# A change to a kernel

A Trainium2 kernel in raw Bass. Each change is traced through the code before it is run; then its result is given, and at the end why.

## The inputs

From the reference program:

~~~python
D_MODEL = 1024
BATCH = 1
SEQ = 512
DEPTH = 2
GRID_W = 64
CTX_LEN = 256
EXPAND = 2
D_INNER = EXPAND * D_MODEL
HG_HEAD_DIM = 128
HG_HEADS = D_INNER // HG_HEAD_DIM
HG_STREAMS = 5
FT_GROUPS = 8
FT_GROUP_DIM = D_INNER // FT_GROUPS
CHUNK = 64
N_MIXERS = 2
N_HGRN = (DEPTH + 1) // 2
N_FOURIER = DEPTH // 2
EPS = 1e-6
DEPTH_2 = 1
N_META = 16
D_RNN = 1024
N_RNN_HEADS = 4
RNN_HEAD_DIM = D_RNN // N_RNN_HEADS
RNN_CONV_WIDTH = 4
RG_LRU_C = 8.0
D_CONV = 1024
CONV_WIDTH = 31
D_FF = 2816
FFN_RESIDUAL_WEIGHT = 0.5
IN_SIZES = (D_RNN, D_RNN, D_CONV, D_CONV, D_MODEL, D_MODEL)
IN_TOTAL = sum(IN_SIZES)
IN_SPLITS = tuple(int(v) for v in np.cumsum(IN_SIZES)[:-1])
_drawn_inputs = setup_inputs
def setup_inputs(seed=0):
    out = dict(first_inputs(seed))
    for name, value in second_inputs(seed + 1).items():
        if name != "x":
            out[name + "_2"] = value
    return out
def setup_inputs(seed=0):
    import zlib
    import numpy as np
    out = dict(_drawn_inputs(seed))
    spreads = {}
    factors = {'ctx': 7.924,
     'c_ctx': 8.0,
     'ada_b': 4.779,
     'norm_g': 3.14,
     'hg_lb_logits': 6.511,
     'hg_norm_g': 4.358,
     'ffn1_norm_2': 6.461,
     'mix_norm_2': 6.388,
     'b_in_2': 9.824,
     'rnn_conv_b_2': 12.127,
     'rg_b_a_2': 61.123,
     'rg_b_x_2': 49.451,
     'conv_dw_b_2': 64.0,
     'conv_ln_g_2': 61.368,
     'conv_ln_b_2': 200.0,
     'conv_b_proj_2': 200.0,
     'ffn2_norm_2': 21.987,
     'final_norm_2': 21.067}
    for name, (base, spread) in spreads.items():
        noise = np.random.default_rng([zlib.crc32(name.encode()), seed]).standard_normal(out[name].shape)
        drawn = base * np.exp(spread * noise) if base else spread * noise
        out[name] = __import__('jax').numpy.asarray(drawn.astype(out[name].dtype))
    for name, factor in factors.items():
        out[name] = (out[name] * factor).astype(out[name].dtype)
    return out
~~~

## The kernel

This version passes the check below. Parts that the changes do not touch are left out, as marked.

~~~python
from contextlib import ExitStack
import numpy as np
import concourse.bass as bass
from concourse import mybir
F32 = mybir.dt.float32
F32R = mybir.dt.float32r
I32 = mybir.dt.int32
ALU = mybir.AluOpType
ACT = mybir.ActivationFunctionType
ds = bass.ds
P = 128
D = 1024
KD = D // P
E = 2048
HEADS = E // P
T = 512
TT = T // P
TC = 256
# ... lines 19 to 21 left out
GROUPS = 8
META = 16
TM = META + T
HALF = TM // 2
# ... lines 26 to 31 left out
EPS = 1e-6
# ... lines 33 to 40 left out
VEC = {}
_at = 0
for _n, _s in _sizes:
    VEC[_n] = _at
    _at += _s
NVEC = _at
PER = {"head": 25 + 2 * (KD - 1), "mix": 74}
WIDE = (0, 1, 2, 3, 4, 5, 7, 8, 10, 11, 12, 13)
RG_A, RG_X = 6, 9
ORDER = ((0, 1, 2, 3, 4), (1, 0, 5, 4, 3))
class Own:
    def __init__(self, eng, sem):
        self.eng, self.sem, self.base, self.i, self.per, self.n = eng, sem, 0, 0, 0, 0
    def mark(self, instruction):
        instruction.then_inc(self.sem, 1)
        self.n += 1
    def wait(self, lag=0):
        self.eng.wait_ge(self.sem, self.i * self.per + self.base + self.n - lag)
    def link(self, instruction):
        self.mark(instruction)
        self.wait()
    def enter(self, i, per):
        self.base += self.n
        self.n, self.i, self.per = 0, i, per
    def leave(self, trips):
        assert self.n == self.per, f"{self.sem.name}: {self.n} signals an iteration, not {self.per}"
        self.base += trips * self.per
        self.n, self.i, self.per = 0, 0, 0
class Region:
    def __init__(self, nc, start):
        self.nc, self.at, self.start = nc, start, start
    def take(self, name, shape, dt=F32):
        size = int(np.prod(shape[1:])) * 4
        tensor = self.nc.alloc_sbuf_tensor_at(name, shape, dt, offset=self.at)
        self.at += (size + 31) // 32 * 32
        return tensor
    def over(self):
        return Region(self.nc, self.at)
# ... lines 79 to 87 left out
    (wide, _), (step, m) = a.ap
    return bass.AP(a.tensor, a.offset, [[wide, P], [b.offset - a.offset, 2], [step, m], [0, n]])
def halves(ap):
    return ap.rearrange("p (a b) -> p a b", a=2)
def program(nc, wts, ada_in, gate_in, x_in, ctx_in, meta_in, vec_in, mask_in, ident_in, dft_in, chan_in, out):
    nblocks = wts.shape[0]
    with ExitStack() as top:
        def sem(name):
            return top.enter_context(nc.semaphore(name))
# ... lines 97 to 100 left out
        vec = g.take("vec", [P, NVEC])
        ones_d = g.take("ones_d", [P, P])
        ones_h = g.take("ones_h", [P, P])
        ident = g.take("ident", [P, P])
# ... lines 105 to 110 stand in the diff
        gates = g.take("gates", [P, 16, 2])
        scale = g.take("scale", [P, 3, KD])
# ... lines 113 to 115 left out
        r = g.over()
# ... lines 117 to 146 left out
        ada_raw = (r_tail.take("ada_raw0", [P, 4, BLK]), h_tail.take("ada_raw1", [P, 12, BLK]))
        ada_row = r_tail.take("ada_row", [2, 4, T])
# ... lines 149 to 159 stand in the diff
        u_hi, u_lo = f.take("u_hi", [P, 2, T], F32R), f.take("u_lo", [P, 2, T], F32R)
        p_hi, p_lo = f.take("p_hi", [P, 2, T], F32R), f.take("p_lo", [P, 2, T], F32R)
        o_sb, yf, yg = f.take("o_sb", [P, 256]), f.take("yf", [P, T]), f.take("yg", [P, T])
# ... lines 163 to 174 stand in the diff
        mk = m.over()
        cv = mk.take("cv", [P, KD, T])
# ... lines 177 to 183 left out
        pp, odd_taps = mk.take("pp", [P, 2, TM]), n2["tmp"][:, 1, 0:T]
        m = m.over()
        mg_hi, mg_lo = m.take("mg_hi", [P, KD, T], F32R), m.take("mg_lo", [P, KD, T], F32R)
        mt, centred_sq = m.take("mt", [P, 2, T]), m.take("centred_sq", [P, KD, T])
        m = b.over()
        fin = m.take("fin", [P, KD, T])
        ps = top.enter_context(nc.psum_tensor("ps", [P, 8, T], F32))
        w_loaded = [sem(f"w_loaded{s}") for s in range(2)]
# ... lines 192 to 198 stand in the diff
        ident_in_s = sem("ident_loaded")
        ADA_LOADS = [(ada_raw[0][:], 0, 4), (ada_raw[1][:, 0:4], 4, 8), (ada_raw[1][:, 4:8], 8, 12),
                     (ada_raw[1][:, 8:12], 12, 16)]
        ada_part = sem("ada_part")
        ada_loaded = [sem(f"ada_loaded{n}") for n in range(len(ADA_LOADS))]
        gate_loaded, gate_used = sem("gate_loaded"), sem("gate_used")
        consts_set = sem("consts_set")
        small = {e: sem(f"small_{e}") for e in ("act", "dve")}
        own_s = {e: sem(f"own_{e}") for e in ("act", "dve")}
        ada_done, ada_copied = sem("ada_done"), sem("ada_copied")
        acc_free = sem("acc_free")
        pe_scan, act_scan, dve_scan = sem("pe_scan"), sem("act_scan"), sem("dve_scan")
        PE_SCAN, ACT_SCAN, DVE_SCAN = 18, 7, 11
        gates_ready = sem("gates_ready")
        k_grown, k_woven = sem("k_grown"), sem("k_woven")
        y_ready, y_hi_ready = sem("y_ready"), sem("y_hi_ready")
        y_cut = sem("y_cut")
        z_taken = sem("z_taken")
        def residual_sems(tag):
            return {k: sem(f"{tag}_{k}") for k in ("res", "sq", "add")}
        def norm_sems(tag):
# ... lines 220 to 232 stand in the diff
        ln_pe, ln_act, ln_dve = sem("ln_pe"), sem("ln_act"), sem("ln_dve")
        ln_norm, ln_silu, ln_hi, ln_lo = [sem(f"ln_{n}") for n in ("norm", "silu", "hi", "lo")]
        conv_done = sem("conv_done")
        YA = {"res": sem("projection_read")}
        mg_sum, mg_hi_s, mg_lo_s = sem("mg_sum"), sem("mg_hi_done"), sem("mg_lo_done")
        def col(name, j, n=1):
            return vec[:, ds(VEC[name] + j, n)]
        def row(t, j):
            return t[:, j] if isinstance(j, int) else t[:, ds(j, 1)].rearrange("p a n -> p (a n)")
# ... lines 242 to 246 left out
            def enter(self, i, per):
                self.i, self.per = i, per
            def leave(self, trips):
                self.base += trips * self.per
                self.i = self.per = 0
            def slot(self, k):
                return k % 2, self.i * (self.per // 2) + (self.base // 2 + k // 2)
            def wait_done(self, eng, k):
                s, use = self.slot(k)
                eng.wait_ge(w_used[s], use + 2)
        block = top.enter_context(nc.Block())
        @block.sync
        def _(sp):
# ... lines 260 to 269 left out
        def _(pool):
# ... lines 271 to 273 left out
            with pool.Fori(0, HEADS) as i:
                pool.wait_ge(gate_used, i + 1)
                pool.dma_start(gate_raw[:], gate_in[ds(i, 1)].rearrange("a p n -> p (a n)")
                               ).then_inc(gate_loaded, 16)
            pool.wait_ge(w_used[1], 3 * HEADS + 1)
            pool.dma_start(x1[:], x_in).then_inc(x1_in_s, 16)
# ... lines 280 to 298 stand in the diff
                        last = nc.tensor.matmul(o, w, xp, start=start and n == 0,
                                                stop=stop and n == 2)
                return last
            def take(k):
                s, use = st.slot(k)
                pe.wait_ge(lo_ready[s], use + 2)
                return s
            def tiles(s, outs, xs, ks, start, stop, first=0):
                for n, k in enumerate(ks):
                    c = slice((first + n) * P, (first + n + 1) * P)
                    last = three(outs, w_hi[:, s, c], w_lo[:, s, c], *xs(k),
                                 start=start and n == 0, stop=stop and n == len(ks) - 1)
                return last
            def whole(hi, lo, a=0, b=T):
                return lambda k: ([hi[:, k, a:b]], [lo[:, k, a:b]])
            def halved(hi, lo):
                return lambda k: ([hi[:, k, 0:HALF], hi[:, k, HALF:TM]],
# ... lines 316 to 323 stand in the diff
                                                start=True, stop=True)
                else:
                    last = nc.tensor.matmul(ps[:, 6, 0:n], ones_d[:], src[:, 0:n], start=True, stop=True)
                last.then_inc(N["mean"], 1)
            def tile_cols(t):
                return slice(t * P, (t + 1) * P)
            pe.sem_inc(w_used[0], 1)
            pe.sem_inc(w_used[1], 1)
            pe.sem_inc(gate_used, 1)
# ... lines 333 to 352 left out
            def as_cut(N, xs, earlier=0):
                def of(k):
                    pe.wait_ge(N["lo"], k + 1 + earlier)
                    return xs(k)
                return of
            def pe_head(i, j):
                def free(k):
                    pe.wait_ge(acc_free, i * 6 + (k + 1))
                def begin_output(k, part):
                    xs = whole(y_hi, y_lo)
# ... lines 363 to 368 left out
                def project(k, part):
# ... lines 370 to 374 left out
                    if part == "a":
                        s = take(k)
                        free(k)
                        xs = whole(h_hi, h_lo)
                        tiles(s, [ps[:, a]], as_cut(N0, xs) if j is None and k == 0 else xs, range(4), True, False)
                    elif part == "b":
                        xs = whole(h_hi, h_lo)
# ... lines 382 to 385 left out
                    elif part == "c":
                        xs = whole(hc_hi, hc_lo, 0, TC)
# ... lines 388 to 481 left out
            def residual(R, trips, nb, xs, n, nk=KD, done=0):
                with pe.Fori(0, trips) as i:
                    st.enter(i, 2 * nb)
                    for a in range(2):
                        o = bank2(2 * a) if n == TM else [ps[:, 2 * a]]
                        for q in range(nb):
                            s = take(a * nb + q)
                            if q == 0:
                                pe.wait_ge(R["res"], i * 2 + (done + a + 1))
                            tiles(s, o, xs, range(q * KD, q * KD + nk), q == 0, q == nb - 1
                                  ).then_inc(w_used[s], 1)
                st.leave(trips)
# ... lines 494 to 496 left out
                tiles(s, [ps[:, k]], as_cut({"lo": y_cut}, whole(y_hi, y_lo)), range(8, 16), False, True
                      ).then_inc(w_used[s], 1)
# ... lines 499 to 501 left out
            def pe_group(i, j):
                def project(k):
# ... lines 504 to 507 left out
                    xs = whole(g_hi, g_lo)
# ... lines 509 to 544 left out
            with pe.Fori(0, GROUPS - 1) as j:
                st.enter(j, 4)
                pe_group(j + 1, j)
            st.leave(GROUPS - 1)
# ... lines 549 to 583 stand in the diff
                for k in range(14):
                    s = take(k)
                    if k in WIDE:
                        p_ = WIDE.index(k)
                        pe.wait_ge(mx_acc, i * 14 + 3 + (WIDE[p_ - 2] if p_ > 1 else WIDE[p_ - 2] - 14))
                        xs = halved(n_hi, n_lo) if k < 6 else whole(n_hi, n_lo, META, TM)
                        o = bank2(2 * (p_ % 2)) if k < 6 else [ps[:, 2 * (p_ % 2)]]
                        tiles(s, o, xs if k else as_cut(NMIX, xs), range(KD), True, True).then_inc(w_used[s], 1)
# ... lines 592 to 603 left out
            for k in range(KD):
                if k == KD - 1:
                    pe.wait_ge(conv_done, 1)
                last = nc.tensor.matmul(ps[:, 6], ones_d[:], cv[:, k], start=k == 0, stop=k == KD - 1)
            last.then_inc(ln_pe, 1)
            residual(YA, 1, 1, whole(a_hi, a_lo), T, done=4)
            for k in range(KD):
                pe.wait_ge(ln_act, k + 1)
                last = nc.tensor.matmul(ps[:, 7], ones_d[:], centred_sq[:, k], start=k == 0, stop=k == KD - 1)
            last.then_inc(ln_pe, 1)
            residual(YA, 1, 1, whole(a_hi, a_lo), T, done=6)
# ... lines 615 to 634 stand in the diff
                act.wait_ge(w_used[s], use + 1)
                run(w_hi[:, s], w_raw[:, s], ACT.Copy).then_inc(hi_ready[s], 1)
            def after(k):
                st.wait_done(act, k)
# ... lines 639 to 647 stand in the diff
                    run(hi(k), tmp(k), ACT.Identity, bias=shift(k)).then_inc(N["hi"], 1)
            def squares(R, src, sq):
                for k in range(KD):
                    if k:
                        act.wait_ge(R["add"], k)
                    run(sq, src(k), ACT.Square).then_inc(R["sq"], 1)
            def square_one(R, m_, src, sq, credit):
                act.wait_ge(R["res"], m_ + (1 + credit))
                act.wait_ge(R["add"], m_ + 2)
                run(sq, src, ACT.Square).then_inc(R["sq"], 1)
# ... lines 658 to 665 stand in the diff
            act.wait_ge(consts_set, 2)
            run(lbt[:, 1:3], lbt[:, 1:3], ACT.Exp).then_inc(small["act"], 1)
            act.wait_ge(consts_set, 3)
            run(rgc[:, 1], rgc[:, 0], ACT.Exp, scale=-1.0).then_inc(small["act"], 1)
            act.wait_ge(x_in_s, 16)
            squares(R0, lambda k: x0[:, k], st_sq[:])
            act.wait_ge(xc_in_s, 16)
            act.wait_ge(R0["add"], KD)
            squares(R0C, lambda k: xc[:, k], st_sq[:, 0:TC])
# ... lines 675 to 681 left out
            def act_head(i, j, f):
# ... lines 683 to 686 left out
                def stage(k):
# ... lines 688 to 691 left out
                    if k == 3:
                        s, _ = st.slot(5)
# ... lines 694 to 782 left out
            def residual(R, trips, nb, src, sq, sums, ahead=True, done=0):
                def one(i):
                    for a in range(2):
                        for q in range(nb):
                            if ahead or not isinstance(i, int):
                                after(a * nb + q)
                        if sums:
                            square_one(R, i * 2 + (a + done), src(i * 2 + (a + done)), sq, 2)
# ... lines 791 to 819 left out
            def act_group(i, j):
# ... lines 821 to 836 left out
                def hi(n, dst, src):
                    if j is not None:
                        pe(n)
                        run(dst, src, ACT.Copy).then_inc(act_ft, 1)
# ... lines 841 to 868 left out
            with act.Fori(0, GROUPS - 1) as j:
                st.enter(j, 4)
# ... lines 871 to 916 stand in the diff
                def out_of(k, dst, func, bias):
                    n = TM if k < 6 else T
                    b0 = 2 * (WIDE.index(k) % 2)
                    acc = ps[:, b0:b0 + 2, 0:HALF] if n == TM else ps[:, b0]
                    run(halves(dst) if n == TM else dst, acc, func, bias=bias).then_inc(mx_acc, 1)
                def heads_out(dst, bias):
                    for a in range(2):
                        last = run(halves(dst[:, a]), ps[:, 4 + 2 * a:6 + 2 * a, 0:HALF], ACT.Sigmoid,
                                   bias=col(bias, i * 2 + a))
# ... lines 926 to 990 left out
            for a in range(2):
                after(a)
                for k in range(4 * a, 4 * a + 4):
                    act.wait_ge(ln_norm, k + 1)
                    run(cv[:, k], cv[:, k], ACT.Silu, bias=col("ln_b", k)).then_inc(ln_silu, 1)
                    act.wait_ge(ln_silu, k + 1)
                    run(n_hi[:, k, 0:T], cv[:, k], ACT.Copy).then_inc(ln_hi, 1)
            st.leave(1)
            with act.Fori(0, KD // 2) as i:
                st.enter(i, 2)
                for a in range(2):
                    after(a)
# ... lines 1003 to 1027 stand in the diff
                tt(w_lo[:, s], w_raw[:, s], w_hi[:, s].bitcast(F32), ALU.subtract).then_inc(lo_ready[s], 1)
            def after(k):
                cut(k + 2)
            def sum_squares(R, n, acc, sq):
                for k in range(n):
                    dve.wait_ge(R["sq"], k + 1)
                    if k:
                        dve.wait_ge(R["add"], k)
                        tt(acc, acc, sq, ALU.add).then_inc(R["add"], 1)
                    else:
                        v.tensor_copy(acc, sq).then_inc(R["add"], 1)
            def norm_apply(N, src, gain, shift, tmp, rt_, hi, lo, inverted=False):
                if not inverted:
                    dve.wait_ge(N["root"], 1)
                    own.link(v.reciprocal(rt_, rt_))
                for k in range(KD + 1):
                    if k < KD:
                        if k > 1:
                            dve.wait_ge(N["lo"], k - 1)
                        stt(tmp(k), src(k), gain(k), rt_, ALU.mult, ALU.mult).then_inc(N["tmp"], 1)
                    if k:
                        dve.wait_ge(N["hi"], k)
                        stt(lo(k - 1), tmp(k - 1), shift(k - 1), hi(k - 1).bitcast(F32), ALU.add, ALU.subtract
                            ).then_inc(N["lo"], 1)
# ... lines 1052 to 1054 left out
            def add_square(R, m_, acc, sq):
                dve.wait_ge(R["sq"], m_ + 1)
                dve.wait_ge(R["add"], m_ + 1)
                tt(acc, acc, sq, ALU.add).then_inc(R["add"], 1)
            def close_sums(R, N, acc, sq):
                dve.wait_ge(R["sq"], KD + 1)
                dve.wait_ge(R["add"], KD + 1)
                tt(acc, acc, sq, ALU.add).then_inc(N["sum"], 1)
            for s in range(2):
                dve.sem_inc(lo_ready[s], 1)
            for R in (RC, RF, RM, RD1, RD2, *RP.values()):
                dve.sem_inc(R["res"], 2)
# ... lines 1067 to 1078 stand in the diff
            own.link(tt(lbt[:, 0], lb[:, 0], lb[:, 1], ALU.max))
            tt(lbt[:, 1:3], lb, lbt[:, 0:1].broadcast_to([P, 2, 2 * HEADS]), ALU.subtract).then_inc(consts_set, 1)
            lam = vec[:, VEC["lam"]:VEC["lam"] + KD]
            own.link(ts(rgc[:, 0], lam, -1.0, None, ALU.mult))
            tt(rgc[:, 0], rgc[:, 0], lam, ALU.max).then_inc(consts_set, 1)
            dve.wait_ge(small["act"], 2)
            own.link(tt(lbt[:, 3], lbt[:, 1], lbt[:, 2], ALU.add))
            own.link(v.reciprocal(lbt[:, 3], lbt[:, 3]))
            own.link(tt(lbt[:, 4], lbt[:, 1], lbt[:, 3], ALU.mult))
            own.mark(ts(lbt[:, 5], lbt[:, 4], -1.0, 1.0, ALU.mult, ALU.add))
            dve.wait_ge(small["act"], 3)
            z, w, w2, p_ = rgc[:, 1], rgc[:, 2], rgc[:, 3], rgc[:, 4]
# ... lines 1091 to 1104 left out
            dve.sem_inc(N0["sum"], 1)
            sum_squares(R0C, KD, st_sum[:, 1, 0:TC], st_sq[:, 0:TC])
            dve.wait_ge(R0C["add"], KD)
            dve.sem_inc(N0C["sum"], 1)
# ... lines 1109 to 1135 left out
            def dve_head(i, j, f):
# ... lines 1137 to 1143 left out
                def modulation():
# ... lines 1145 to 1150 left out
                    for n in range(KD):
                        for a, raw in enumerate((gate_raw[:], w_raw[:, s])):
                            src = raw[:, n * P:(n + 1) * P]
# ... lines 1154 to 1206 left out
                def passed(g_):
                    pe((12, 14, 16)[g_])
                    whole_tile = tree(LEVELS)
                    acc = ps[:, 4 + g_ % 2].rearrange("p (x c) -> p x c", c=P)
# ... lines 1211 to 1292 left out
            def residual(R, trips, nb, out_row, factor, n, sums, N=None, ahead=True, done=0):
                if sums and not done:
                    open_sums(R, *sums)
                def one(i, cuts):
                    for a in range(2):
                        for q in range(nb):
                            if cuts:
                                after(a * nb + q)
                        st.wait_done(dve, a * nb + nb - 1)
                        m_ = i * 2 + (a + done)
                        r_ = out_row(m_)
                        acc = ps[:, 2 * a:2 * a + 2, 0:HALF] if n == TM else ps[:, 2 * a]
                        r_ = halves(r_) if n == TM else r_
                        stt(r_, acc, factor(m_), r_, ALU.mult, ALU.add).then_inc(R["res"], 1)
                        if sums:
                            add_square(R, m_, *sums)
# ... lines 1309 to 1342 left out
            def dve_group(i, j):
                def lo(n, dst, src, hi):
                    if j is not None:
                        dve.wait_ge(act_ft, j * 8 + n)
                        tt(dst, src, hi.bitcast(F32), ALU.subtract).then_inc(dve_ft, 1)
# ... lines 1348 to 1377 left out
            with dve.Fori(0, GROUPS - 1) as j:
                st.enter(j, 4)
                own.enter(j, 2)
                dve_group(j + 1, j)
# ... lines 1382 to 1426 stand in the diff
            after(0)
            with dve.Fori(0, KD // 2) as i:
# ... lines 1429 to 1436 left out
                def tap(a, t):
                    dst = (row(cv, i * 2 + a), odd_taps)[t % 2]
                    src = vpad[:, META + t:META + t + T]
# ... lines 1440 to 1448 left out
                    if t == DW - 1:
                        own.wait()
                        dst = row(cv, i * 2 + a)
# ... lines 1452 to 1456 left out
                def product(a):
# ... lines 1458 to 1468 left out
                for t in range(RW):
                    for a in range(2):
                        src = xpad[:, a, t:t + TM]
# ... lines 1472 to 1528 left out
            def gated(i, a, done):
# ... lines 1530 to 1559 left out
            with dve.Fori(0, KD // 2) as i:
                st.enter(i, 2)
                for a in range(2):
# ... lines 1563 to 1565 left out
                    stt(mt[:, a], ps[:, 2 * a], col("cpb", m_), row(gate[:, 1], m_), ALU.add, ALU.mult
                        ).then_inc(YA["res"], 1)
                    dve.wait_ge(YA["res"], i * 2 + (a + KD + 3))
                    tt(mt[:, a], mt[:, a], row(gate[:, 0], m_), ALU.add).then_inc(mg_sum, 1)
# ... lines 1570 to 1580 stand in the diff
                stt(fin[:, k], hb[:, k, META:TM], col("out_g", k), n2["sq"][:, 0, 0:T], ALU.mult, ALU.mult
                    ).then_inc(NOUT["lo"], 1)
def _cols(a):
    return np.asarray(a).reshape(-1, P).T
def _blocks(w, ks=None):
    w = np.asarray(w)
    k, m = w.shape[0] // P, w.shape[1] // P
    tiles = w.reshape(k, P, m, P).transpose(2, 1, 0, 3)
# ... lines 1589 to 1596 left out
def _stream(i):
# ... lines 1598 to 1612 left out
    def feed_forward(name):
        gu, down = _blocks(i[name + "_w_gu_2"][0])[0], _blocks(i[name + "_w_down_2"][0], FF_GROUPS)
        blocks, at = [], 0
        for n, d in zip(FF_GROUPS, down):
            for j in range(at, at + n):
                blocks += [gu[j], gu[FT + j]]
            blocks += list(d)
            at += n
        return blocks
# ... lines 1622 to 1666 left out
    return masks, np.eye(P, dtype=np.float32), np.ascontiguousarray(seq), np.ascontiguousarray(chan)
# ... lines 1668 to 1684 left out
~~~

## The check

Each version is built for the chip and then run in the instruction-level simulator with its race detector on. The run must end, and the outputs must be finite and agree with the reference within bounds. A version can fail by a data race, a semaphore race, a deadlock, NaN or inf, wrong values, a read of memory that it has not written, or a refusal by the build. The simulator fills memory that was never written with NaN and refuses most reads of bytes that still belong to an earlier tile.

## Change 1, to the kernel above

~~~diff
--- before.py
+++ after.py
@@ -105,6 +105,7 @@
         eps = g.take("eps", [P, 1])
         zero = g.take("zero", [P, 1])
         tiny = g.take("tiny", [P, 1])
+        eps_sq = g.take("eps_sq", [P, 1])
         unused = g.take("unused", [P, 1])
         ada0 = g.take("ada0", [P, 16, 2])
         ada1 = g.take("ada1", [P, 16, 2])
@@ -149,11 +150,19 @@
         f = r.over()
         x1 = f.take("x1", [P, KD, T])
         n1 = {k: f.take(f"n1_{k}", [P, 2 if k == "tmp" else 1, T]) for k in ("sum", "sq", "tmp")}
+        f_in = f.over()
         g_hi, g_lo = f.take("g_hi", [P, KD, T], F32R), f.take("g_lo", [P, KD, T], F32R)
         F_hi = f.take("F_hi", [P, TT, T], F32R)
         F_lo = f.take("F_lo", [P, TT, T], F32R)
         C_hi = f.take("C_hi", [P, 2, 2, 2, P], F32R)
         C_lo = f.take("C_lo", [P, 2, 2, 2, P], F32R)
+        q = f_in.over()
+        xg_hi, xg_lo = q.take("xg_hi", [P, KD, TM], F32R), q.take("xg_lo", [P, KD, TM], F32R)
+        hid1_hi, hid1_lo = q.take("hid1_hi", [P, 8, TM], F32R), q.take("hid1_lo", [P, 8, TM], F32R)
+        sg1, hid1 = q.take("sg1", [P, TM]), q.take("hid1", [P, TM])
+        both_sum, rate1 = q.take("both_sum", [P, TM]), q.take("rate1", [P, TM])
+        meta, meta_g = q.take("meta", [P, KD, META]), q.take("meta_g", [P, KD, META])
+        fgain, fgain_sq = q.take("fgain", [P, KD]), q.take("fgain_sq", [P, KD])
         raw = f.over()
         F_raw, C_raw = raw.take("F_raw", [P, TT, T]), raw.take("C_raw", [P, 2, 2, 2, P])
         u_st, zf_st = f.take("u_st", [P, 2, T]), f.take("zf_st", [P, 2, T])
@@ -163,12 +172,12 @@
         b = g.over()
         hb = b.take("hb", [P, KD, TM])
         n2 = {k: b.take(f"n2_{k}", [P, 2 if k == "tmp" else 1, TM]) for k in ("sum", "sq", "tmp")}
-        squares8 = b.over().take("squares8", [P, KD, TM])
         n_hi, n_lo = b.take("n_hi", [P, KD, TM], F32R), b.take("n_lo", [P, KD, TM], F32R)
         assert b.at <= r.at
         m = b.over()
         hid_hi, hid_lo = m.take("hid_hi", [P, 8, TM], F32R), m.take("hid_lo", [P, 8, TM], F32R)
         sg, hid = m.take("sg", [P, TM]), m.take("hid", [P, TM])
+        rate2 = m.take("rate2", [P, TM])
         m = b.over()
         a_hi, a_lo = m.take("a_hi", [P, KD, T], F32R), m.take("a_lo", [P, KD, T], F32R)
         gate = m.take("gate", [P, 2, KD, T])
@@ -192,7 +201,6 @@
         hi_ready = [sem(f"hi_ready{s}") for s in range(2)]
         lo_ready = [sem(f"lo_ready{s}") for s in range(2)]
         w_used = [sem(f"w_used{s}") for s in range(2)]
-        phase_over = sem("phase_over")
         vec_in_s, x_in_s, xc_in_s, const_in_s, dft_in_s, chan_in_s, x1_in_s, meta_in_s, out_s = [
             sem(n) for n in ("vec_loaded", "x_loaded", "ctx_loaded", "const_loaded", "dft_loaded",
                              "chan_loaded", "x1_loaded", "meta_loaded", "out_stored")]
@@ -220,13 +228,14 @@
             return {k: sem(f"{tag}_{k}") for k in ("sum", "mean", "root", "tmp", "hi", "lo")}
         N0, N0C, N1, NFIN, NF1, NMIX, NF2, NOUT = [
             norm_sems(t) for t in ("n0", "n0c", "n1", "nfin", "nf1", "nmix", "nf2", "nout")]
-        R0, R0C, RC, RF, RA, RD1, RM, RD2 = [
-            residual_sems(t) for t in ("r0", "r0c", "rc", "rf", "ra", "rd1", "rm", "rd2")]
+        R0, R0C, RC, RF, RD1, RM, RD2 = [
+            residual_sems(t) for t in ("r0", "r0c", "rc", "rf", "rd1", "rm", "rd2")]
+        meta_scaled, meta_hi = sem("meta_scaled"), sem("meta_hi")
         ft_acc, pe_ft, act_ft, dve_ft = sem("ft_acc"), sem("pe_ft"), sem("act_ft"), sem("dve_ft")
         dft_split = {e: sem(f"dft_split_{e}") for e in ("act", "dve")}
         ffn = {}
         for f_ in ("f1", "f2"):
-            sems = {k: sem(f"{f_}_{k}") for k in ("gate", "up", "hi", "lo")}
+            sems = {k: sem(f"{f_}_{k}") for k in ("scaled", "gate", "up", "product", "hi", "lo")}
             ffn |= {f"{f_}{c}": (sems, n_ * 8) for n_, c in enumerate("abc")}
         RP = {t: {"res": sem(f"{t}_res")} for t in ("f1a", "f1b", "f2a", "f2b")}
         mx_acc, mx_act, mx_dve = sem("mx_acc"), sem("mx_act"), sem("mx_dve")
@@ -280,19 +289,14 @@
             pool.wait_ge(y_cut, HEADS)
             pool.dma_start(F_raw[:], dft_in).then_inc(dft_in_s, 16)
             pool.dma_start(C_raw[:], chan_in).then_inc(chan_in_s, 16)
-            pool.wait_ge(NFIN["mean"], 1)
-            pool.dma_start(hb[:, :, 0:META], meta_in).then_inc(meta_in_s, 16)
+            pool.wait_ge(dve_ft, GROUPS * 8 + 1)
+            pool.dma_start(meta[:], meta_in).then_inc(meta_in_s, 16)
             pool.wait_ge(NOUT["lo"], KD)
             pool.dma_start(out, fin[:]).then_inc(out_s, 16)
             pool.wait_ge(out_s, 16)
         @block.tensor
         def _(pe):
             st = Stream()
-            over = [0]
-            def phase_end():
-                over[0] += 1
-                pe.drain().then_inc(phase_over, 1)
-                pe.wait_ge(phase_over, 3 * over[0])
             def three(outs, whi, wlo, xhi, xlo, start, stop):
                 for n, (w, x) in enumerate(((whi, xhi), (whi, xlo), (wlo, xhi))):
                     for o, xp in zip(outs, x):
@@ -316,8 +320,11 @@
                                   [lo[:, k, 0:HALF], lo[:, k, HALF:TM]])
             def bank2(b):
                 return [ps[:, b, 0:HALF], ps[:, b + 1, 0:HALF]]
-            def mean(N, n, src):
-                pe.wait_ge(N["sum"], 1)
+            def mean(N, n, src, added=None):
+                if added:
+                    pe.wait_ge(added["add"], KD + 1)
+                else:
+                    pe.wait_ge(N["sum"], 1)
                 if n == TM:
                     for q in range(2):
                         last = nc.tensor.matmul(ps[:, 6 + q, 0:HALF], ones_d[:], src[:, q * HALF:(q + 1) * HALF],
@@ -549,35 +556,45 @@
             pe_group(None, GROUPS - 1)
             pe.wait_ge(dve_ft, GROUPS * 8 + 1)
             residual(RF, KD // 2, 2, whole(y_hi, y_lo), T)
-            mean(NFIN, T, n1["sum"][:, 0])
-            for k in range(KD):
-                pe.wait_ge(RA["sq"], k + 1)
-                for q in range(2):
-                    last = nc.tensor.matmul(ps[:, 6 + q, 0:HALF], ones_d[:], squares8[:, k, q * HALF:(q + 1) * HALF],
-                                            start=k == 0, stop=k == KD - 1)
-            last.then_inc(NF1["mean"], 1)
-            def feed_forward(tags, N, last_tag, n):
-                inner = halved(n_hi, n_lo) if n == TM else whole(n_hi, n_lo, META, TM)
-                xs = as_cut(N, inner)
-                hs = halved(hid_hi, hid_lo) if n == TM else whole(hid_hi, hid_lo, META, TM)
+            def feed_forward(tags, N, last_tag, n, x_, h_, late_mean):
+                halves_ = n == TM
+                inner = halved(*x_) if halves_ else whole(*x_, META, TM)
+                hs = halved(*h_) if halves_ else whole(*h_, META, TM)
+                arriving = as_cut(N, inner)
+                def first(k):
+                    if k == KD - 2:
+                        late_mean()
+                    return arriving(k)
+                def one(S, i, before, xs):
+                    st.enter(i, 2)
+                    for k, reader in ((0, "scaled"), (1, "up")):
+                        s = take(k)
+                        if k and before_R:
+                            pe.wait_ge(before_R["res"], KD + 2)
+                        pe.wait_ge(S[reader], i + (before + 1))
+                        o = bank2(2 * k) if halves_ else [ps[:, 2 * k]]
+                        tiles(s, o, inner if k else xs, range(KD), True, True).then_inc(w_used[s], 1)
+                before_R = None
                 for tag, count in zip(tags, FF_GROUPS):
                     S, before = ffn[tag]
-                    with pe.Fori(0, count) as i:
-                        st.enter(i, 2)
-                        for k, reader in ((0, "gate"), (1, "up")):
-                            s = take(k)
-                            if k and before:
-                                pe.wait_ge(before_R["res"], KD + 2)
-                            pe.wait_ge(S[reader], i + (before + 1))
-                            o = bank2(2 * k) if n == TM else [ps[:, 2 * k]]
-                            tiles(s, o, xs if k == 0 else inner, range(KD), True, True).then_inc(w_used[s], 1)
-                    st.leave(count)
+                    early = 0 if before else 1
+                    if early:
+                        one(S, 0, 0, first)
+                        if halves_:
+                            pe.wait_ge(RF["add"], KD + 1)
+                            nc.tensor.matmul(ps[:, 4], ones_d[:], n1["sum"][:, 0], start=True, stop=True
+                                             ).then_inc(NFIN["mean"], 1)
+                        st.leave(1)
+                    with pe.Fori(0, count - early) as i:
+                        one(S, i, before + early, inner)
+                    st.leave(count - early)
                     R = RP.get(tag, last_tag)
-                    pe.wait_ge(S["gate"], before + count + 1)
+                    pe.wait_ge(S["scaled"], before + count + 1)
                     residual(R, KD // 2, 1, as_cut(S, hs, before + 1), n, count)
                     pe.wait_ge(R["res"], KD + (2 if tag == tags[-1] else 1))
                     before_R = R
-            feed_forward(("f1a", "f1b", "f1c"), NF1, RD1, TM)
+            feed_forward(("f1a", "f1b", "f1c"), NF1, RD1, TM, (xg_hi, xg_lo), (hid1_hi, hid1_lo),
+                         lambda: mean(NF1, TM, both_sum, RF))
             mean(NMIX, TM, n2["sum"][:, 0])
             with pe.Fori(0, KD // 2) as i:
                 st.enter(i, 14)
@@ -615,20 +632,14 @@
             residual(YA, KD // 2, 1, as_cut({"lo": ln_lo}, whole(n_hi, n_lo)), T, done=8)
             pe.wait_ge(YA["res"], 2 * KD + 2)
             residual(RM, KD // 2, 1, as_cut({"lo": mg_lo_s}, whole(mg_hi, mg_lo)), T)
-            mean(NF2, T, n2["sum"][:, 0])
-            phase_end()
-            feed_forward(("f2a", "f2b", "f2c"), NF2, RD2, T)
+            feed_forward(("f2a", "f2b", "f2c"), NF2, RD2, T, (n_hi, n_lo), (hid_hi, hid_lo),
+                         lambda: mean(NF2, T, n2["sum"][:, 0], RM))
             mean(NOUT, T, n2["sum"][:, 0])
         @block.scalar
         def _(act):
             st = Stream()
-            over = [0]
             own = Own(act, own_s["act"])
             run = nc.scalar.activation
-            def phase_end():
-                over[0] += 1
-                act.drain().then_inc(phase_over, 1)
-                act.wait_ge(phase_over, 3 * over[0])
             def cut(k):
                 s, use = st.slot(k)
                 act.wait_ge(w_loaded[s], use * 16 + 16)
@@ -639,9 +650,9 @@
                 cut(k + 2)
             def fetch_root():
                 run(unused[:], eps[:], ACT.Sqrt)
-            def root(N, acc, rt_):
+            def root(N, acc, rt_, floor=eps[:]):
                 act.wait_ge(N["mean"], 1)
-                run(rt_, acc, ACT.Sqrt, bias=eps[:]).then_inc(N["root"], 1)
+                run(rt_, acc, ACT.Sqrt, bias=floor).then_inc(N["root"], 1)
             def norm_hi(N, hi, tmp, shift):
                 for k in range(KD):
                     act.wait_ge(N["tmp"], k + 1)
@@ -658,8 +669,6 @@
             for sem_ in (acc_free, ft_acc, mx_acc):
                 act.sem_inc(sem_, 2)
             act.sem_inc(act_scan, ACT_SCAN)
-            for tag in ("f1a", "f2a"):
-                act.sem_inc(ffn[tag][0]["gate"], 1)
             act.wait_ge(vec_in_s, 16)
             run(csil[:], vec[:, VEC["c"]:VEC["c"] + 2 * KD].rearrange("p (k n) -> p k n", n=2), ACT.Silu
                 ).then_inc(small["act"], 1)
@@ -871,46 +880,49 @@
                 act_group(j + 1, j)
             st.leave(GROUPS - 1)
             act_group(None, GROUPS - 1)
-            residual(RF, KD // 2, 2, lambda m_: row(x1, m_), n1["sq"][:, 0], True)
+            def raw_residual(R, N, trips, nb, src, hi, gain, sq):
+                for i in range(trips):
+                    st.enter(0, 2 * nb)
+                    for a in range(2):
+                        for q in range(nb):
+                            after(a * nb + q)
+                        m_ = i * 2 + a
+                        act.wait_ge(R["res"], m_ + 3)
+                        run(hi(m_), src(m_), ACT.Identity, bias=zero[:], scale=gain(m_)).then_inc(N["hi"], 1)
+                        act.wait_ge(R["add"], m_ + 1)
+                        run(sq, src(m_), ACT.Square).then_inc(R["sq"], 1)
+                    st.leave(1)
+            act.wait_ge(meta_scaled, 1)
+            run(xg_hi[:, :, 0:META], meta_g[:], ACT.Copy).then_inc(meta_hi, 1)
+            raw_residual(RF, NF1, KD // 2, 2, lambda m_: row(x1, m_), lambda m_: row(xg_hi, m_)[:, META:TM],
+                         lambda m_: fgain[:, ds(m_, 1)], n1["sq"][:, 0])
             fetch_root()
-            act.wait_ge(NFIN["sum"], 1)
-            root(NFIN, ps[:, 6], n1["sq"][:, 0])
-            act.wait_ge(meta_in_s, 16)
-            for k in range(KD):
-                act.wait_ge(RA["res"], k + 1)
-                run(squares8[:, k], hb[:, k], ACT.Square).then_inc(RA["sq"], 1)
-            def block_norm(N, n):
+            root(NF1, ps[:, 6:8, 0:HALF], halves(rate1[:]), eps_sq[:])
+            root(NFIN, ps[:, 4], n1["sq"][:, 0])
+            def block_norm(N):
                 fetch_root()
                 act.wait_ge(N["sum"], 1)
-                if n == TM:
-                    root(N, ps[:, 6:8, 0:HALF], halves(n2["sq"][:, 0]))
-                    norm_hi(N, lambda k: n_hi[:, k], lambda k: n2["tmp"][:, k % 2], lambda k: zero[:])
-                else:
-                    root(N, ps[:, 6], n2["sq"][:, 0, 0:T])
-                    norm_hi(N, lambda k: n_hi[:, k, META:TM], lambda k: n2["tmp"][:, k % 2, 0:T],
-                            lambda k: zero[:])
-            def feed_forward(tags, last_R, n, last):
+                root(N, ps[:, 6:8, 0:HALF], halves(n2["sq"][:, 0]))
+                norm_hi(N, lambda k: n_hi[:, k], lambda k: n2["tmp"][:, k % 2], lambda k: zero[:])
+            def feed_forward(tags, last_R, n, last, gated, product, hi):
                 c0 = TM - n
                 for tag, count in zip(tags, FF_GROUPS):
                     S, before = ffn[tag]
                     with act.Fori(0, count) as i:
                         st.enter(i, 2)
                         after(0)
-                        acc = ps[:, 0:2, 0:HALF] if n == TM else ps[:, 0]
-                        dst = halves(sg[:]) if n == TM else sg[:, 0:n]
-                        act.wait_ge(S["up"], i + (before + 1))
-                        run(dst, acc, ACT.Silu).then_inc(S["gate"], 1)
+                        act.wait_ge(S["scaled"], i + (before + 2))
+                        run(gated[:, 0:n], gated[:, 0:n], ACT.Silu).then_inc(S["gate"], 1)
                         after(1)
-                        act.wait_ge(S["up"], i + (before + 2))
-                        run(row(hid_hi, i)[:, c0:TM], hid[:, 0:n], ACT.Copy).then_inc(S["hi"], 1)
+                        act.wait_ge(S["product"], i + (before + 1))
+                        run(row(hi, i)[:, c0:TM], product[:, 0:n], ACT.Copy).then_inc(S["hi"], 1)
                     st.leave(count)
                     final = tag == tags[-1]
                     residual(last_R if final else RP[tag], KD // 2, 1,
                              lambda m_: row(hb, m_)[:, c0:TM], n2["sq"][:, 0, 0:n], final,
                              not (final and last))
-            block_norm(NF1, TM)
-            feed_forward(("f1a", "f1b", "f1c"), RD1, TM, False)
-            block_norm(NMIX, TM)
+            feed_forward(("f1a", "f1b", "f1c"), RD1, TM, False, sg1, hid1, hid1_hi)
+            block_norm(NMIX)
             with act.Fori(0, KD // 2) as i:
                 st.enter(i, 14)
                 own.enter(i, 4)
@@ -1003,25 +1015,20 @@
                     act.wait_ge(mg_sum, i * 2 + (a + 1))
                     run(row(mg_hi, i * 2 + a), mt[:, a], ACT.Copy).then_inc(mg_hi_s, 1)
             st.leave(KD // 2)
-            residual(RM, KD // 2, 1, lambda m_: row(hb, m_)[:, META:TM], n2["sq"][:, 0, 0:T], True)
-            act.wait_ge(NF2["sum"], 1)
-            phase_end()
-            block_norm(NF2, T)
-            feed_forward(("f2a", "f2b", "f2c"), RD2, T, True)
+            raw_residual(RM, NF2, KD // 2, 1, lambda m_: row(hb, m_)[:, META:TM], lambda m_: row(n_hi, m_)[:, META:TM],
+                         lambda m_: col("ffn2_g", m_), n2["sq"][:, 0, 0:T])
+            fetch_root()
+            root(NF2, ps[:, 6], rate2[:, 0:T])
+            feed_forward(("f2a", "f2b", "f2c"), RD2, T, True, sg, hid, hid_hi)
             fetch_root()
             act.wait_ge(NOUT["sum"], 1)
             root(NOUT, ps[:, 6], n2["sq"][:, 0, 0:T])
         @block.vector
         def _(dve):
             st = Stream()
-            over = [0]
             own = Own(dve, own_s["dve"])
             v = nc.vector
             tt, ts, stt = v.tensor_tensor, v.tensor_scalar, v.scalar_tensor_tensor
-            def phase_end():
-                over[0] += 1
-                dve.drain().then_inc(phase_over, 1)
-                dve.wait_ge(phase_over, 3 * over[0])
             def cut(k):
                 s, use = st.slot(k)
                 dve.wait_ge(hi_ready[s], use + 1)
@@ -1067,12 +1074,14 @@
             dve.sem_inc(dve_ft, 1)
             dve.sem_inc(YA["res"], 2)
             for tag in ("f1a", "f2a"):
+                dve.sem_inc(ffn[tag][0]["scaled"], 1)
                 dve.sem_inc(ffn[tag][0]["up"], 1)
                 dve.sem_inc(ffn[tag][0]["lo"], 1)
             v.memset(ones_d[:], 1.0 / D)
             v.memset(ones_h[:], 1.0 / P)
             v.memset(eps[:], EPS)
             v.memset(tiny[:], 2.0 ** -100)
+            v.memset(eps_sq[:], EPS * EPS)
             v.memset(zero[:], 0.0).then_inc(consts_set, 1)
             dve.wait_ge(vec_in_s, 16)
             lb = vec[:, VEC["lb"]:VEC["lb"] + 4 * HEADS].rearrange("p (n c) -> p n c", n=2)
@@ -1382,45 +1391,100 @@
             st.leave(GROUPS - 1)
             own.leave(GROUPS - 1)
             dve_group(None, GROUPS - 1)
-            residual(RF, KD // 2, 2, lambda m_: row(x1, m_), lambda m_: row(gates, m_ + KD)[:, 0:1], T,
-                     (n1["sum"][:, 0], n1["sq"][:, 0]), NFIN)
-            dve.wait_ge(NFIN["root"], 1)
-            own.link(v.reciprocal(n1["sq"][:, 0], n1["sq"][:, 0]))
-            for k in range(KD):
-                stt(hb[:, k, META:TM], x1[:, k], col("final_g", k), n1["sq"][:, 0], ALU.mult, ALU.mult
-                    ).then_inc(RA["res"], 1)
-            dve.wait_ge(RA["res"], KD)
-            dve.sem_inc(NF1["sum"], 1)
-            def block_norm(N, name, n):
+            def raw_residual(R, N, trips, nb, src, factor, gain, hi, lo, add):
+                with dve.Fori(0, trips) as i:
+                    st.enter(i, 2 * nb)
+                    for a in range(2):
+                        for q in range(nb):
+                            after(a * nb + q)
+                        st.wait_done(dve, a * nb + nb - 1)
+                        m_ = i * 2 + a
+                        stt(src(m_), ps[:, 2 * a], factor(m_), src(m_), ALU.mult, ALU.add).then_inc(R["res"], 1)
+                        dve.wait_ge(N["hi"], m_ + 1)
+                        stt(lo(m_), src(m_), gain(m_), hi(m_).bitcast(F32), ALU.mult, ALU.subtract
+                            ).then_inc(N["lo"], 1)
+                        dve.wait_ge(R["sq"], m_ + 1)
+                        dve.wait_ge(R["add"], m_ + 1)
+                        add(m_).then_inc(R["add"], 1)
+                st.leave(trips)
+            def spread(a, n):
+                return vec[:, VEC[a]:VEC[a] + KD].unsqueeze(2).broadcast_to([P, KD, n])
+            def gains(a):
+                return vec[:, VEC[a]:VEC[a] + KD]
+            dve.wait_ge(meta_in_s, 16)
+            tt(meta_g[:], meta[:], spread("ffn1_g", META), ALU.mult).then_inc(meta_scaled, 1)
+            own.mark(tt(fgain[:], gains("final_g"), gains("ffn1_g"), ALU.mult))
+            own.mark(tt(fgain_sq[:], gains("final_g"), gains("final_g"), ALU.mult))
+            own.link(v.memset(both_sum[:, META:TM], 0.0))
+            own.mark(ts(fgain_sq[:], fgain_sq[:], EPS, None, ALU.add))
+            own.mark(v.memset(n1["sum"][:, 0], 0.0))
+            dve.wait_ge(meta_hi, 1)
+            own.link(tt(xg_lo[:, :, 0:META], meta_g[:], xg_hi[:, :, 0:META].bitcast(F32), ALU.subtract))
+            own.link(tt(meta_g[:], meta[:], meta[:], ALU.mult))
+            for n in (4, 2):
+                own.link(tt(meta_g[:, 0:n], meta_g[:, 0:n], meta_g[:, n:2 * n], ALU.add))
+            own.link(tt(both_sum[:, 0:META], meta_g[:, 0], meta_g[:, 1], ALU.add))
+            ts(both_sum[:, 0:META], both_sum[:, 0:META], KD * (EPS - EPS * EPS), None, ALU.add
+               ).then_inc(RF["add"], 1)
+            def add_both(m_):
+                tt(n1["sum"][:, 0], n1["sum"][:, 0], n1["sq"][:, 0], ALU.add)
+                return stt(both_sum[:, META:TM], n1["sq"][:, 0], fgain_sq[:, ds(m_, 1)], both_sum[:, META:TM],
+                           ALU.mult, ALU.add)
+            raw_residual(RF, NF1, KD // 2, 2, lambda m_: row(x1, m_), lambda m_: row(gates, m_ + KD)[:, 0:1],
+                         lambda m_: fgain[:, ds(m_, 1)], lambda m_: row(xg_hi, m_)[:, META:TM],
+                         lambda m_: row(xg_lo, m_)[:, META:TM], add_both)
+            def block_norm(N, name):
+                norm_apply(N, lambda k: hb[:, k], lambda k: col(name, k), lambda k: zero[:],
+                           lambda k: n2["tmp"][:, k % 2], n2["sq"][:, 0], lambda k: n_hi[:, k], lambda k: n_lo[:, k])
+            def feed_forward(tags, last_R, N, n, last, rate_, gated, product, hi, lo, meanwhile):
                 c0 = TM - n
-                norm_apply(N, lambda k: hb[:, k, c0:TM], lambda k: col(name, k), lambda k: zero[:],
-                           lambda k: n2["tmp"][:, k % 2, 0:n], n2["sq"][:, 0, 0:n],
-                           lambda k: n_hi[:, k, c0:TM], lambda k: n_lo[:, k, c0:TM])
-            def feed_forward(tags, last_R, N, n, last):
-                c0 = TM - n
+                def one(S, i, before, aside):
+                    acc = [ps[:, 2 * k:2 * k + 2, 0:HALF] if n == TM else ps[:, 2 * k] for k in range(2)]
+                    g_, p_, r_ = [halves(t_[:]) if n == TM else t_[:, 0:n] for t_ in (gated, product, rate_)]
+                    st.enter(i, 2)
+                    st.wait_done(dve, 0)
+                    tt(g_, acc[0], r_, ALU.mult).then_inc(S["scaled"], 1)
+                    after(0)
+                    aside()
+                    st.wait_done(dve, 1)
+                    dve.wait_ge(S["lo"], i + (before + 1))
+                    tt(p_, acc[1], r_, ALU.mult).then_inc(S["up"], 1)
+                    dve.wait_ge(S["gate"], i + (before + 1))
+                    dve.wait_ge(S["up"], i + (before + 2))
+                    tt(product[:, 0:n], product[:, 0:n], gated[:, 0:n], ALU.mult).then_inc(S["product"], 1)
+                    after(1)
+                    dve.wait_ge(S["hi"], i + (before + 1))
+                    tt(row(lo, i)[:, c0:TM], product[:, 0:n], row(hi, i)[:, c0:TM].bitcast(F32),
+                       ALU.subtract).then_inc(S["lo"], 1)
                 for tag, count in zip(tags, FF_GROUPS):
                     S, before = ffn[tag]
-                    with dve.Fori(0, count) as i:
-                        st.enter(i, 2)
-                        after(0)
-                        after(1)
-                        st.wait_done(dve, 1)
-                        dve.wait_ge(S["gate"], i + (before + 2))
-                        dve.wait_ge(S["lo"], i + (before + 1))
-                        acc = ps[:, 2:4, 0:HALF] if n == TM else ps[:, 2]
-                        a, b_ = (halves(hid[:]), halves(sg[:])) if n == TM else (hid[:, 0:n], sg[:, 0:n])
-                        tt(a, acc, b_, ALU.mult).then_inc(S["up"], 1)
-                        dve.wait_ge(S["hi"], i + (before + 1))
-                        tt(row(hid_lo, i)[:, c0:TM], hid[:, 0:n], row(hid_hi, i)[:, c0:TM].bitcast(F32),
-                           ALU.subtract).then_inc(S["lo"], 1)
-                    st.leave(count)
+                    early = 0 if before else len(meanwhile)
+                    for n_, aside in enumerate(meanwhile[0:early]):
+                        one(S, 0, n_, aside)
+                        st.leave(1)
+                    with dve.Fori(0, count - early) as i:
+                        one(S, i, before + early, lambda: None)
+                    st.leave(count - early)
                     final = tag == tags[-1]
                     sums = (n2["sum"][:, 0, 0:n], n2["sq"][:, 0, 0:n]) if final else None
                     residual(last_R if final else RP[tag], KD // 2, 1, lambda m_: row(hb, m_)[:, c0:TM],
                              lambda m_: 0.5, n, sums, N, not (final and last))
-            block_norm(NF1, "ffn1_g", TM)
-            feed_forward(("f1a", "f1b", "f1c"), RD1, NMIX, TM, False)
-            block_norm(NMIX, "mix_g", TM)
+            def invert_final():
+                dve.wait_ge(NFIN["root"], 1)
+                own.link(v.reciprocal(n1["sq"][:, 0], n1["sq"][:, 0]))
+            def final_norm(ks):
+                def of():
+                    for k in ks:
+                        own.mark(stt(hb[:, k, META:TM], x1[:, k], col("final_g", k), n1["sq"][:, 0],
+                                     ALU.mult, ALU.mult))
+                    if ks[-1] == KD - 1:
+                        own.link(v.tensor_copy(hb[:, :, 0:META], meta[:]))
+                return of
+            dve.wait_ge(NF1["root"], 1)
+            own.link(v.reciprocal(rate1[:], rate1[:]))
+            feed_forward(("f1a", "f1b", "f1c"), RD1, NMIX, TM, False, rate1, sg1, hid1, hid1_hi, hid1_lo,
+                         (lambda: None, invert_final, final_norm(range(0, 4)), final_norm(range(4, KD))))
+            block_norm(NMIX, "mix_g")
             own.mark(v.memset(vpad[:, 0:DW - 1], 0.0))
             own.link(v.memset(xpad[:, :, 0:RW - 1], 0.0))
             st.enter(0, 14)
@@ -1570,11 +1634,15 @@
                     dve.wait_ge(mg_hi_s, m_ + 1)
                     tt(row(mg_lo, m_), mt[:, a], row(mg_hi, m_).bitcast(F32), ALU.subtract).then_inc(mg_lo_s, 1)
             st.leave(KD // 2)
-            residual(RM, KD // 2, 1, lambda m_: row(hb, m_)[:, META:TM], lambda m_: 1.0, T,
-                     (n2["sum"][:, 0, 0:T], n2["sq"][:, 0, 0:T]), NF2)
-            phase_end()
-            block_norm(NF2, "ffn2_g", T)
-            feed_forward(("f2a", "f2b", "f2c"), RD2, NOUT, T, True)
+            total, square = n2["sum"][:, 0, 0:T], n2["sq"][:, 0, 0:T]
+            v.memset(total, 0.0).then_inc(RM["add"], 1)
+            raw_residual(RM, NF2, KD // 2, 1, lambda m_: row(hb, m_)[:, META:TM], lambda m_: 1.0,
+                         lambda m_: col("ffn2_g", m_), lambda m_: row(n_hi, m_)[:, META:TM],
+                         lambda m_: row(n_lo, m_)[:, META:TM], lambda m_: tt(total, total, square, ALU.add))
+            dve.wait_ge(NF2["root"], 1)
+            own.link(v.reciprocal(rate2[:, 0:T], rate2[:, 0:T]))
+            feed_forward(("f2a", "f2b", "f2c"), RD2, NOUT, T, True, rate2, sg, hid, hid_hi, hid_lo,
+                         (lambda: None,))
             dve.wait_ge(NOUT["root"], 1)
             own.link(v.reciprocal(n2["sq"][:, 0, 0:T], n2["sq"][:, 0, 0:T]))
             for k in range(KD):
~~~

### Trace

1. Hunks in order.
- Allocation: `eps_sq` added. Region `q` starts after `n1` and holds xg, hid1, sg1, both_sum, rate1, meta and fgain. `squares8` goes, `rate2` comes.
- Semaphores: `phase_over` and RA go; `meta_scaled`, `meta_hi`, `scaled` and `product` come.
- Pool: the meta load goes to `meta`, gated by `dve_ft`.
- PE: `mean` may wait on `add`. `feed_forward` peels one trip and puts the mean at `KD - 2`. NFIN goes to bank 4. The NF2 mean and `phase_end()` before f2 are removed.
- ACT: `raw_residual`, a floor argument in `root`, and `feed_forward` driven by `scaled`/`product`.
- DVE: `raw_residual` after the group loop and for RM, meta preparation, `one` with asides.

2. Algebra. Is the merged norm right? With x and final gain f, the block norm becomes x·f·g / sqrt(mean(x²f²) + eps·mean(x²) + eps²). `fgain_sq` is f² + EPS, and the floor is EPS². For meta columns the added constant is KD·(EPS − EPS²) on each of 128 partitions. Times 1/1024 that gives EPS − EPS², and the floor restores EPS. The tree 4, 2, then 0+1 sums eight rows. The values agree.

3. Bytes of `q`: xg 33792, hid1_hi/lo 33792, sg1 and hid1 4224, both_sum and rate1 4224, metas 1024, gains 64, total 77120. In `f` after `n1`: g 32768, F 16384, C 8192, u_st/zf_st 8192, u/p 16384, so 81920 and more. `q` stays inside the old extent. `meta`, at 76032, lies over `p_hi`. The pool waits `dve_ft` ≥ 65, the same value PE needs before RF. The group's last reads stand in omitted lines, but that count closes every DVE step of the groups, and DVE, ACT and PE writes in `q` follow from it through `meta_in_s`, `meta_scaled` and `NF1["lo"]`.

4. Meta preparation. ACT copies `meta_g` after `meta_scaled`. Does DVE overwrite it early? `dve.wait_ge(meta_hi, 1)` precedes both later writes. `fgain` is written after `meta_scaled`, but ACT first reads it after `R["res"]` ≥ 3, which follows it on DVE. The `own.link` calls cover the DVE read-after-writes.

5. RF counts. `res` starts at 2, so m gives m+3; ACT waits m+3. `add` starts at 1 from the `ts`; m gives m+2. ACT square m waits m+1, and so does DVE add m. For m=0: 3, 1. For m=4: 7, 5. For m=7: 10, 8; the final `add` is 9 = KD+1, what the mean waits for. In `add_both` the first `tt` has no signal, but the following `stt` on the same FIFO queue carries one, and the next trip waits for it.

6. PSUM at RF → f1. The first f1 block writes banks 0 and 1. Does DVE still read bank 0 for m=6? PE waits `scaled` ≥ 1 (preset), `NF1["lo"]` ≥ 1 (m=0 only) and `lo_ready` for f1 block 0. With nb=2, DVE in trip 3 runs after(0), after(1), `stt` m=6, after(2), after(3), `stt` m=7. f1 block 0 is cut by after(2), which is behind the m=6 read. That read is therefore ordered. Bank 2 is written by block 1, only after block 0 has waited `lo` ≥ 8, which follows the m=7 read. This junction closes.

7. f1 trips. Gate block i waits `scaled` ≥ i+1; DVE gives i+2 after reading bank 0, so block i follows the read of i−1. `up` behaves the same way. ACT waits `scaled` ≥ i+2, DVE waits `gate` ≥ i+1, ACT waits `product` ≥ i+1, DVE waits `hi` ≥ i+1, then `lo` gives i+2. Removing the ACT preset of `gate` fits. The late mean writes banks 6 and 7 inside an open group of banks 0 and 1, which are other zero regions. ACT waits for NFIN before its first `after(0)`; PE needs only blocks 0 and 1 for it, both cut in RF's last trip. No cycle. `hb` is written after RF is wholly used, and the last aside links.

8. RM → f2, where the mean and `phase_end()` are gone. What orders PE's first write of bank 0 in f2 against DVE's read for RM m=6? Here nb=1. DVE trip 3, a=0 runs:
- `after(0)`, that is `cut(2)`, the next trip's block 0, hence f2 block 0;
- `st.wait_done(dve, 0)`;
- `stt(src(m_), ps[:, 2 * a], ...)`, m=6, reading bank 0.
Now the cut comes before the read, unlike step 6.

9. PE side. `residual(RM, ...)` in trip 3: a=0 waits `res` ≥ 7 and fills bank 0. a=1 waits `res` ≥ 8, reached by m=5, and fills bank 2. No wait follows. In f2, `one(S, 0, 0, first)` does:
- `take(0)`: `lo_ready[0]` for f2 block 0, signalled before the m=6 `stt`;
- `before_R` is None, and it applies only to k=1;
- `S["scaled"]` ≥ 1: preset by `dve.sem_inc`;
- `first(0)`: `NF2["lo"]` ≥ 1, given by m=0.
Then the matmul writes `ps[:, 0]` with start=True. None of these follows the m=6 read.

10. Could another path order it? DVE's cut waits `hi_ready`, from ACT's `after(0)`, which ACT issues before its own wait `R["res"]` ≥ 9. The wait on `mg_lo_s` concerns earlier DVE work. `first` waits `lo` ≥ 7 at k=6, which does imply m=6 was read, but six contraction tiles (k=0 to 5) have been issued into bank 0 by then. Elsewhere this reuse is guarded: `pe.wait_ge(R["res"], KD + (2 if tag == tags[-1] else 1))` after each feed-forward residual and `pe.wait_ge(YA["res"], 2 * KD + 2)` before RM. After RM nothing similar stands. The removed `mean(NF2, ...)` had waited for the closed sum. The pair is a PE write against a VectorE read of one bank and all quadrants; the Trainium skill's PSUM page makes that a collision or overwritten data.

11. Remaining f2 places. Bank 2 is safe because block 1 comes after `lo` ≥ 8. `RM["add"]` starts at 1 through the memset and ends at 9. `rate2` lies over the old `gate`, read before RM began. `n_hi` is rewritten only after `RM["res"]` ≥ 3, behind PE's last YA reads. The new operands are scalars of shape [P, 1] and fp32 tiles, with one PSUM input per DVE instruction. All legal.

12. Weighing. Arithmetic, space, counts and the RF junction hold. The one fault is at RM → f2: PE's first matmul into bank 0 has no semaphore path from DVE's `stt` for m=6. In time, PE's block for m=7 often gives DVE room, so values might survive, but a detector that follows semaphore order should report the pair. The forecast is a data race on PSUM bank 0.

Verdict before the run: it fails with a data race (chance of passing: 17 in 100).

### Result

The version read memory that it had not written, or went out of bounds.

~~~text
RuntimeError: Attempt to read data for sbuf tensor hid1_lo_116 (id: 73) accessed memory that's potentially conflicting with
  - C_lo_112 (line 74, 
~~~

## Trying a fix

The message names `hid1_lo` bytes still held by `C_lo`; the rest is cut. From `f_in`, `C_lo` covers 53248-57344 and `hid1_lo` row 3 covers 57024-59136. In DVE's `feed_forward`, each of four peeled trips calls `one(S, 0, n_, aside)`, so `row(lo, i)` writes row 0 four times; the loop then restarts at row 0 with `i`. ACT fills `hi` rows over the full count. PE's row-3 read needs `lo` ≥ 5 and the last `scaled`, both possible before row 3 is written (count likely 8). The change's `one(S, 0, ...)` peel lost the offset for `lo` and `hi`. The repair supplies a row offset apart from `before`, which spans groups and cannot index rows. f2's peel shares it. Steps 8-10's bank 0 race needs its own wait.

~~~diff
--- before.py
+++ after.py
@@ -633,4 +633,5 @@
             pe.wait_ge(YA["res"], 2 * KD + 2)
             residual(RM, KD // 2, 1, as_cut({"lo": mg_lo_s}, whole(mg_hi, mg_lo)), T)
+            pe.wait_ge(RM["res"], KD + 1)
             feed_forward(("f2a", "f2b", "f2c"), NF2, RD2, T, (n_hi, n_lo), (hid_hi, hid_lo),
                          lambda: mean(NF2, T, n2["sum"][:, 0], RM))
@@ -1439,5 +1440,5 @@
             def feed_forward(tags, last_R, N, n, last, rate_, gated, product, hi, lo, meanwhile):
                 c0 = TM - n
-                def one(S, i, before, aside):
+                def one(S, i, before, at, aside):
                     acc = [ps[:, 2 * k:2 * k + 2, 0:HALF] if n == TM else ps[:, 2 * k] for k in range(2)]
                     g_, p_, r_ = [halves(t_[:]) if n == TM else t_[:, 0:n] for t_ in (gated, product, rate_)]
@@ -1455,5 +1456,5 @@
                     after(1)
                     dve.wait_ge(S["hi"], i + (before + 1))
-                    tt(row(lo, i)[:, c0:TM], product[:, 0:n], row(hi, i)[:, c0:TM].bitcast(F32),
+                    tt(row(lo, i + at)[:, c0:TM], product[:, 0:n], row(hi, i + at)[:, c0:TM].bitcast(F32),
                        ALU.subtract).then_inc(S["lo"], 1)
                 for tag, count in zip(tags, FF_GROUPS):
@@ -1461,8 +1462,8 @@
                     early = 0 if before else len(meanwhile)
                     for n_, aside in enumerate(meanwhile[0:early]):
-                        one(S, 0, n_, aside)
+                        one(S, 0, n_, n_, aside)
                         st.leave(1)
                     with dve.Fori(0, count - early) as i:
-                        one(S, i, before + early, lambda: None)
+                        one(S, i, before + early, early, lambda: None)
                     st.leave(count - early)
                     final = tag == tags[-1]
~~~

Peeled trips now write rows 0 to `early` - 1 and the loop continues from `early`, so each `lo` row pairs with ACT's `hi` row and is written before its count. All signal counts stay. `RM["res"]` starts at 2 and reaches KD + 1 with m=6, whose DVE step needs no f2 matmul, so the wait closes bank 0 without a cycle. A fault behind the stop, in left-out lines, remains the risk; passing is likelier than not. Chance of passing: 82 in 100.

The patched version passed the check.

The pass confirms the row repair: `i + at` makes each peeled trip and each loop trip write its own row, in f1 and in f2 through the same `one`. It cures the fault and keeps the asides and the peeled trips. The added `RM["res"]` wait gives up the overlap of f2's first matmuls with DVE's m=6 step. No run tested it alone, so its need rests on the printed lines, and the patched version was not run on a chip.

## Why change 1 failed

The deciding rule, no read of bytes that still belong to an earlier tile, is the checker's. Before the change one DVE loop, `with dve.Fori(0, count) as i`, gave both the counts and the row, so DVE wrote the same rows as ACT and PE read no row that f1a had left out.

The fault is wider than row 3. With `before` stepping by 8, f1a has 8 trips (the line that sets `FF_GROUPS` is left out): trips 0 to 3 all write row 0, trips 4 to 7 write rows 0 to 3, and rows 4 to 7 are never written in f1a. By the code, a chip would multiply leftover bytes in rows 4 to 7 and, in the rows that are written, products less another trip's high row: wrong values (not run).

The trace in hindsight. Step 7 fell short by an omission. It recounted `scaled`, `up`, `product` and `lo` through the trips correctly but never evaluated `row(lo, i)` or `row(hi, i)`, taking correct counts for correct rows. Substituting the second aside would have shown it: `one(S, 0, n_, aside)` has `i` = 0, so row 0 is written again, while ACT's unpeeled `act.Fori(0, count)` writes row 1. Step 12's "The one fault" was therefore false, and its forecast of a data race named the wrong failure. Step 11's "All legal" holds for the operand forms it lists, but the step missed that f2, with one aside, also leaves its first group's last row unwritten.

The bank 0 gap of steps 8 to 10 follows from the printed lines, but no run shows it: it lies later than f1, where the failing run stopped, and the patched version closes it together with the row repair. Its PE wait asks for `RM["res"]` ≥ 9, the count that the m=6 `stt` supplies. Step 3's byte sums recount correctly, but its mention of PE writes in `q` is a slip that decides nothing: PE writes only PSUM and only reads `q`.

To carry over. When trips are peeled off a loop whose index selects a buffer row, evaluate the row expression on every engine for each peeled trip and the last loop trip, and compare the writer's rows with the reader's.
